# A change to a kernel

A Trainium2 kernel in raw Bass. Each change is traced through the code before it is run; then its result is given, and at the end why.

## The inputs

From the reference program:

~~~python
D_MODEL = 1024
BATCH = 1
SEQ = 256
DEPTH = 1
N_HEADS = 16
N_KV_GROUPS = 4
HEADS_PER_GROUP = N_HEADS // N_KV_GROUPS
D_QK = 96
D_V = 64
CMP_BLOCK = 32
CMP_STRIDE = 16
CMP_HIDDEN = 256
SLC_BLOCK = 64
SLC_TOPN = 16
SLC_QUERY_BLOCK = 64
WINDOW = 512
WIN_QUERY_BLOCK = 128
ATTN_SCALE = D_QK ** -0.5
FORCE_BONUS = 1e6
N_BUCKETS = 32
MAX_DISTANCE = 128
CONV_CHANNELS = D_MODEL
CONV_WIDTH = 31
PEER_HEADS = 8
PEER_NKEYS = 128
PEER_EXPERTS = PEER_NKEYS * PEER_NKEYS
PEER_DQ = 256
PEER_TOPK = 16
PEER_TOKEN_BLOCK = 128
Q_COLS = N_HEADS * D_QK
K_COLS = N_KV_GROUPS * D_QK
V_COLS = N_KV_GROUPS * D_V
NSA_GATE_COLS = 3 * N_HEADS
GLU_COLS = 2 * CONV_CHANNELS
MERGE_COLS = 2 * D_MODEL
IN_SPLITS = (Q_COLS, K_COLS, K_COLS, K_COLS, V_COLS, V_COLS, V_COLS, NSA_GATE_COLS, GLU_COLS, MERGE_COLS)
IN_COLS = sum(IN_SPLITS)
NORM_EPS = 1e-6
NEG_INF = -1e30
kernel_name = 'hybrid_nsa_conformer_peer_block'
~~~

The reference program's inputs, by name, type and shape:

~~~text
x: float32 [1, 256, 1024]
c: float32 [1, 1024]
w_ada: float32 [1, 1024, 6144]
b_ada: float32 [1, 6144]
g_pre_mix: float32 [1, 1024]
g_post_mix: float32 [1, 1024]
g_pre_ffn: float32 [1, 1024]
g_post_ffn: float32 [1, 1024]
rel_table: float32 [32, 16]
w_in: float32 [1, 1024, 7600]
cmp_w1k: float32 [1, 3072, 256]
cmp_w2k: float32 [1, 256, 96]
cmp_pos_k: float32 [1, 32, 96]
cmp_w1v: float32 [1, 2048, 256]
cmp_w2v: float32 [1, 256, 64]
cmp_pos_v: float32 [1, 32, 64]
w_attn_out: float32 [1, 1024, 1024]
conv_w: float32 [1, 31, 1, 1024]
conv_b: float32 [1, 1024]
conv_ln_g: float32 [1, 1024]
conv_ln_b: float32 [1, 1024]
w_conv_out: float32 [1, 1024, 1024]
w_out: float32 [1, 1024, 1024]
peer_wq: float32 [1, 1024, 2048]
peer_subkeys: float32 [1, 8, 2, 128, 128]
peer_u: float32 [1, 16384, 1024]
peer_v: float32 [1, 16384, 1024]
~~~

## The kernel

This version passes the check below. Parts that the changes do not touch are left out, as marked.

~~~python
from contextlib import ExitStack
import numpy as np
import concourse.bass as bass
from concourse import mybir
F32 = mybir.dt.float32
I32 = mybir.dt.int32
U32 = mybir.dt.uint32
ALU = mybir.AluOpType
ACT = mybir.ActivationFunctionType
AX = mybir.AxisListType.X
P = 128
D = 1024
DT = D // P
SEQ = 256
TT = SEQ // P
HEADS = 16
GROUPS = 4
REP = HEADS // GROUPS
DQK = 96
DV = 64
# ... lines 21 to 32 left out
PH = 8
NK = 128
TOPK = 16
# ... lines 36 to 40 left out
RING = 8
ROUND = 8
CH = 4
CPT = NE // CH
HU = 1
SEG = HU * TOPK // CH
UNITS = TT * CPT // SEG
CO_FIRST = 2
CO_STEP = {2: 2, 6: 3, 10: 4, 14: 5, TT * HEADS: 6, TT * HEADS + 1: 7}
T_GLU, T_MERGE, T_QUAD, T_VC, T_V, T_CO, T_AO, T_OUT, T_WQ, TILES = 0, 16, 32, 53, 55, 63, 71, 79, 87, 103
# ... lines 51 to 59 stand in the diff
VHALF = (2 * GROUPS * DV + 3 * HEADS) // 2
def row_places():
    order, place, before, seen = list(range(SOON)), [], [], {}
    for n in range(TT * NE):
        if n == LATE:
            order = list(range(SOON, SLOTS)) + order
# ... lines 66 to 70 left out
    return place, before
PLACE, BEFORE = row_places()
# ... lines 73 to 80 stand in the diff
        last[s] = n
    return place, turn, prior
SLOT, TURN, PRIOR = tile_places()
# ... lines 84 to 87 left out
class Chain:
# ... lines 89 to 94 left out
    def link(self, ins):
        self.eng.wait_ge(self.sem, self.add(ins))
# ... lines 97 to 102 left out
def build(nc, a, out):
    ctx = ExitStack()
    with ctx:
        def sb(name, shape, dt=F32):
            return ctx.enter_context(nc.sbuf_tensor(name, shape, dt))
        def sem(name):
            return ctx.enter_context(nc.semaphore(name))
        ring = sb("ring", [P, RING, D])
# ... lines 111 to 119 left out
        qk = sb("qk", [P, HEADS * SEQ + GROUPS * 3 * SEQ])
        qf = qk[:, 0:HEADS * SEQ]
        qT = qf.rearrange("p (h t) -> p h t", t=SEQ)
        kT_ = qk[:, HEADS * SEQ:]
        kT = kT_.rearrange("p (g b t) -> p g b t", g=GROUPS, b=3)
        subk = kT_[:, D:D + 2 * PH * NK].rearrange("p (m k) -> p m k", k=NK)
        V = sb("V", [P, TT, 2 * GROUPS * DV])
        gates = sb("gates", [P, TT, 3, HEADS])
        upad = upad_.rearrange("p (j t) -> p j t", j=DT)
        y = sb("y", [P, DT, SEQ])
        yf = y[:, :, :].rearrange("p a b -> p (a b)")
        swork = yf[:, 0:512].rearrange("p (m k) -> p m k", k=NK)
        cand = yf[:, 512:1024].rearrange("p (h c) -> p h c", h=2)
        cwork = yf[:, 1024:1536].rearrange("p (h c) -> p h c", h=2)
        oneh = yf[:, 1536:1536 + 2 * TOPK * TOPK].rearrange("p (u e c) -> p u e c", u=2, c=TOPK)
        sig = sb("sig", [P, 2 * DT, SEQ])
        first_ada = [adaw[:, s, :] for s in range(8)] + [sig[:, 4 * s:4 * s + 4, :].rearrange("p a b -> p (a b)") for s in range(4)]
# ... lines 137 to 146 stand in the diff
        kcA, kcB, vcAB = (sc[:, 1024 * i:1024 * i + 1024] for i in range(3))
        ssb = sc[:, :].rearrange("p (t m k) -> p t m k", t=TT, k=NK)
        pair = sb("pair", [P, 2 * D])
# ... lines 150 to 155 stand in the diff
        spare = sb("spare", [P, 2 * D])
        PcT = spare[:, 1024:2048].rearrange("p (u t) -> p u t", u=2)
        htok = spare[0:NCG, 0:512].rearrange("p (u n) -> p u n", u=2)
# ... lines 159 to 166 stand in the diff
        pre = sb("pre", [P, 2 * DT])
        scale1 = sb("scale1", [P, DT])
# ... lines 169 to 187 left out
        Z = sb("Z", [P, 2, 2])
        rz = sb("rz", [P, 2, 2])
        ident = sb("ident", [P, P])
# ... lines 191 to 193 left out
        eps = sb("eps", [P, 1])
        turned = sb("turned", [P, 1])
        ss = sb("ss", [P, 8])
        std = sb("std", [P, 8])
        rstd = sb("rstd", [P, 8])
# ... lines 199 to 215 left out
        pb = ctx.enter_context(nc.psum_tensor("pb", [P, 8, 512], F32))
        s_x, s_c, s_cols, s_tbl, s_oh, s_small = (sem(n) for n in
                                                  ("x_in", "c_in", "cols_in", "table_in", "onehot_in", "small_in"))
        ring_in = [sem(f"ring_in{i}") for i in range(RING)]
        ada_in = [sem(f"ada_in{i}") for i in range(2 * DT)]
        a_xh = sem("a_xhatT")
        ada_more = [sem(f"ada_more{i}") for i in range(8)]
        rev_out, w1_in, sub_in = sem("rev_out"), sem("w1_in"), sem("sub_in")
        tb_in = [sem(f"tb_in{i}") for i in range(2)]
        ring_used, ada_used = sem("ring_used"), sem("ada_used")
        v_sc, v_p, v_pc, a_o = sem("v_sc"), sem("v_p"), sem("v_pc"), sem("a_o")
        g_const, g_rowok, g_chain = sem("g_const"), sem("g_rowok"), sem("g_chain")
        a_c, a_ss, a_std, a_rev = (sem(n) for n in ("a_c", "a_ss", "a_std", "a_rev"))
# ... lines 229 to 231 left out
        a_cexp, a_exp, a_pt, a_pct, a_h2T, a_q, a_wexp = (
            sem(n) for n in ("a_cexp", "a_exp", "a_pt", "a_pct", "a_h2T", "a_q", "a_wexp"))
        a_s = sem("a_s")
        a_turn, a_gl, a_dg = sem("a_turn"), sem("a_gl"), sem("a_dg")
# ... lines 236 to 244 stand in the diff
            sem(n) for n in ("v_cs", "v_csub", "v_mx", "v_m", "v_x2",
                             "v_h2"))
        v_idx, v_wsub, v_cf, v_out = sem("v_idx"), sem("v_wsub"), sem("v_cf"), sem("v_out")
        row_in = [sem(f"row_in{i}") for i in range(SLOTS)]
        v_dot, p_row_used = sem("v_dot"), sem("p_row_used")
        o_done = sem("o_done")
        v_vec, p_vec, a_vec, rows_out, rows_in = (sem(n) for n in ("v_vec", "p_vec", "a_vec", "rows_out", "rows_in"))
# ... lines 252 to 260 left out
            return tt, g * REP + n % REP, g, n % REP, P * (tt + 1)
        NU = TT * HEADS
# ... lines 263 to 270 stand in the diff
                sp.dma_start(first_ada[2 * k + 1], a["w_ada"][DT + k]).then_inc(ada_in[DT + k], 16)
                sp.dma_start(ring[:, k, :], a["w_stream"][k]).then_inc(ring_in[k], 16)
            sp.dma_start(table[0:BUCKETS, :], a["rel_table"]).then_inc(s_tbl, 16)
            sp.dma_start(ohr, a["onehot_rev"]).then_inc(s_oh, 16)
            sp.dma_start(posk[:, :], a["pos_k"]).then_inc(s_small, 16)
            sp.dma_start(posv[:, :], a["pos_v"]).then_inc(s_small, 16)
            sp.dma_start(w2k[:, :, :], a["w2k"]).then_inc(s_small, 16)
            sp.dma_start(w2v[:, :, :], a["w2v"]).then_inc(s_small, 16)
            def load(n):
                sp.wait_ge(ring_used, PRIOR[n] + 1)
                sp.dma_start(ring[:, SLOT[n], :], a["w_stream"][n]).then_inc(ring_in[SLOT[n]], 16)
            for n in range(RING, T_REV):
                load(n)
            sp.wait_ge(a_rev, 1)
            sp.dma_start(rev_dram, revsb[:, 0:REV].unsqueeze(1).broadcast_to((HEADS, COPIES, REV))
                         ).then_inc(rev_out, 16)
            for n in range(T_REV, TILES):
                load(n)
                i = n - T_W1 - 2
                if i == 0:
                    sp.wait_ge(ada_used, 48)
                if 0 <= i < 8:
                    ls = slice(i * CMP_L // 8, (i + 1) * CMP_L // 8)
                    sp.dma_start(w1[:, ls, :], a["w1k"][:, ls, :]).then_inc(w1_in, 16)
            for t in range(TT):
                for hf in range(2):
                    sp.wait_ge(v_out, 2 * t + hf + 1)
                    sp.dma_start(out[t * P:(t + 1) * P, hf * 512:(hf + 1) * 512],
                                 x[:, t, hf * 512:(hf + 1) * 512]).then_inc(o_done, 16)
            sp.wait_ge(o_done, 32 * TT)
        @block.gpsimd
        def _(g):
            g_ch = Chain(g, g_chain)
            g_ch.link(nc.gpsimd.memset(table[BUCKETS:BUCKETS + 1, :], NEG))
            nc.gpsimd.memset(eps[:, :], EPS).then_inc(g_const, 1)
            nc.gpsimd.memset(ones[:, :], 1.0 / D).then_inc(g_const, 1)
            g_ch.link(nc.gpsimd.memset(ident[:, :], 0.0))
            nc.gpsimd.affine_select(out=ident[:, :], in_=ident[:, :], compare_op=ALU.not_equal, fill=1.0, base=0,
                                    pattern=[[-1, P]], channel_multiplier=1).then_inc(g_const, 1)
            nc.gpsimd.iota(iota16[:, :], pattern=[[1, TOPK]], base=0, channel_multiplier=0,
                           allow_small_or_imprecise_dtypes=True).then_inc(g_const, 1)
            nc.gpsimd.memset(tbc[:, 0, :, NFAR:NCMP], NEG).then_inc(g_rowok, 1)
# ... lines 313 to 318 stand in the diff
                    g.dma_start(adaw[:, k, :], a["w_ada"][i * 8 + k]).then_inc(ada_more[k], 16)
            g.wait_ge(a_vec, 1)
# ... lines 321 to 330 left out
                                        [[REV - 1, COPIES], [COPIES * REV, HEADS // 2], [1, SEQ]])).then_inc(tb_in[half], 16)
            g.wait_ge(p_s, NU)
# ... lines 333 to 338 stand in the diff
                            ).then_inc(rows_in, 16)
            g.wait_ge(v_mx, 2 * NU)
            g.wait_ge(v_m, DT)
            for n in range(TT * NE):
# ... lines 343 to 353 stand in the diff
                    out=rowat[PLACE[n]], out_offset=None, in_=a["peer_uv"],
                    in_offset=bass.IndirectOffsetOnAxis(ap=idx[:, c, e:e + 1], axis=0),
                ).then_inc(row_in[PLACE[n]], 16)
        @block.tensor
        def _(pe):
            mm = nc.tensor.matmul
            pe.wait_ge(g_const, 4)
# ... lines 361 to 369 left out
            def column_tile(bank, tile, src, ready=None, count=lambda k: k + 1):
                w = ring[:, SLOT[tile], :]
                pe.wait_ge(ring_in[SLOT[tile]], 16 * TURN[tile])
                for k in range(DT):
                    if ready is not None:
                        pe.wait_ge(ready, count(k))
                    last = mm(pb[:, bank, 0:SEQ], w[:, k * P:(k + 1) * P], src[:, k, :],
                              start=(k == 0), stop=(k == DT - 1))
                last.then_inc(ring_used, 1)
# ... lines 379 to 383 left out
            for k in range(DT):
                pe.wait_ge(ring_in[k], 16)
# ... lines 386 to 389 left out
                last.then_inc(ring_used, 1)
# ... lines 391 to 395 left out
            def token_tile(k, tile, src, banks, width):
                w = ring[:, SLOT[tile], :]
                pe.wait_ge(ring_in[SLOT[tile]], 16 * TURN[tile])
                for t in range(TT):
                    for hf in range(2):
                        last = mm(pb[:, banks[t] + hf, 0:width], src[:, k, t * P:(t + 1) * P],
                                  w[:, hf * width:(hf + 1) * width], start=(k == 0), stop=(k == DT - 1))
                last.then_inc(ring_used, 1)
# ... lines 404 to 491 left out
            def values(gi, piece):
# ... lines 493 to 502 left out
                for b, kb in mine:
                    last = mm(o, V[:, kb, (b * GROUPS + g) * DV:(b * GROUPS + g + 1) * DV],
                              PT[:, gi % 2, b * (tt + 1) + kb, :], start=False, stop=((b, kb) == products[-1]))
                    if (b, kb) == products[-1]:
                        last.then_inc(p_o, 1)
            for n in range(NU + 2):
# ... lines 509 to 518 left out
                if n in CO_STEP:
                    pe.wait_ge(v_cs, min(n // REP + 1, GROUPS * TT))
                    pe.wait_ge(v_zb, CO_STEP[n])
# ... lines 522 to 526 left out
            pe.wait_ge(v_zb, DT)
            pe.wait_ge(a_o, 2 * (GROUPS * TT - 1))
            for j in range(DT):
# ... lines 530 to 545 stand in the diff
                    n = c * CH + e
                    pe.wait_ge(row_in[PLACE[n]], landed(n))
                    pe.wait_ge(a_dg, n + 1)
                    for hf in range(2):
                        last = mm(pb[:, 4 + 2 * t + hf, :], diag[:, c % DEEP, e, :],
# ... lines 551 to 597 stand in the diff
                   ACT.Copy).then_inc(a_xh, 1)
            def evac(n, dst, func):
                act.wait_ge(ring_used, max(n + 1, ROUND))
                fn(dst, pb[:, n if n < ROUND else n % 4, 0:SEQ], func).then_inc(a_evac, 1)
            for n in range(T_MERGE):
                j = n // 2
                if n % 2 == 0:
                    evac(n, upad[:, j, PADT:PADT + SEQ], ACT.Copy)
                else:
                    evac(n, y[:, j, :], ACT.Sigmoid)
                if n == 13:
                    act.wait_ge(p_rev, 1)
                    fn(revsb, pb[0:HEADS, 4, :], ACT.Copy, scale=1.0 / SCALE).then_inc(a_rev, 1)
# ... lines 611 to 616 left out
            for n in range(T_QUAD, T_VC):
                quad, i = divmod(n - T_QUAD, 3)
                act.wait_ge(ring_used, n + 1)
                fn(head_columns(quad, i)[0:DQK, :], pb[0:DQK, n % 4, 0:SEQ], ACT.Copy).then_inc(a_evac, 1)
                fn(head_columns(quad, 3)[i * BLK:(i + 1) * BLK, :], pb[DQK:P, n % 4, 0:SEQ], ACT.Copy).then_inc(a_evac, 1)
            for n in range(T_VC, T_V):
                act.wait_ge(ring_used, n + 1)
                for hf in range(2):
                    for to in range(2):
                        fn(vcT[to * DV:(to + 1) * DV, 2 * (n - T_VC) + hf, :], pb[hf * DV:(hf + 1) * DV, n % 4, 0:SEQ],
                           ACT.Copy).then_inc(a_evac, 1)
            act.wait_ge(p_vec, 1)
            fn(vrow[:, :], pb[0:4 * DT, 7, 256:256 + P], ACT.Copy).then_inc(a_vec, 1)
            act.wait_ge(ring_used, T_CO)
            for t in range(TT):
                fn(V[:, t, 0:VHALF], pb[:, 2 * t, 0:VHALF], ACT.Copy).then_inc(a_v, 1)
                fn(V[:, t, VHALF:512], pb[:, 2 * t + 1, 0:512 - VHALF], ACT.Copy).then_inc(a_v, 1)
# ... lines 634 to 643 left out
            for j in range(DT):
                fn(y[:, j, :], y[:, j, :], ACT.Silu, scale=cols[:, C_LG + j:C_LG + j + 1],
                   bias=cols[:, C_LB + j:C_LB + j + 1]).then_inc(a_z, 1)
# ... lines 647 to 654 left out
            fn(vcv[:, :], pb[0:NCMP, 5, 256:256 + GROUPS * DV], ACT.Copy).then_inc(a_vc, 1)
            def exps(n):
                tt, h, g, hh, keys = unit_keys(n)
                for b in range(2):
                    act.wait_ge(v_mx, 2 * n + b + 1)
                    fn(S[:, n % 4, b, 0:keys], S[:, n % 4, b, 0:keys], ACT.Exp, scale=-1.0, bias=nm[:, n % 2, b:b + 1],
                       accum_out=Z[:, n % 2, b:b + 1]).then_inc(a_exp, 1)
            def probabilities_out(n):
                tt, h, g, hh, keys = unit_keys(n)
                gi = n // REP
                act.wait_ge(p_t, n + 1)
                if gi >= 2 and hh == 0:
                    act.wait_ge(p_o, gi - 1)
                fn(PT[:, gi % 2, 0:2 * (tt + 1), hh * P:(hh + 1) * P],
                   pb[:, 2 + n % 2, 0:2 * P * (tt + 1)].rearrange("p (k t) -> p k t", t=P), ACT.Copy).then_inc(a_pt, 1)
            def attention_out(gi):
                tt, g = group_of(gi)
                act.wait_ge(p_o, gi + 1)
                o = pb[0:DV, 6 + gi % 2, :].rearrange("p (a b t) -> p a b t", b=2, t=P)
                for odd in range(2):
                    fn(hT[odd * DV:(odd + 1) * DV, 2 * g:2 * g + 2, tt * P:(tt + 1) * P], o[:, :, odd, :],
                       ACT.Copy).then_inc(a_o, 1)
            for n in range(NU + 2):
                gi = n // REP
                if n < NU:
                    exps(n)
                    if n % REP == 0:
                        act.wait_ge(v_csub, gi + 1)
                        fn(Sc[:, :, :], Sc[:, :, :], ACT.Exp, scale=SCALE).then_inc(a_cexp, 1)
                if n >= 2:
                    probabilities_out(n - 2)
                if n < NU and n % REP == 3:
                    act.wait_ge(p_ct, gi + 1)
                    if gi >= 2:
                        act.wait_ge(p_o, gi - 1)
                    fn(PcT[0:NCMP, gi % 2, :], pb[0:NCMP, 5, :], ACT.Copy).then_inc(a_pct, 1)
                if n >= 2 * REP + 2 and n % REP == 2:
                    attention_out((n - 2 * REP - 2) // REP)
# ... lines 693 to 715 stand in the diff
            def gelu_next():
                fn(turned[:, :], eps[:, :], ACT.Gelu_apprx_tanh).then_inc(a_turn, 1)
            def coefficients(c):
# ... lines 719 to 721 left out
                for f, (lo, hi) in enumerate(shares_of(c)):
                    act.wait_ge(v_dot, c * CH + hi)
                    fn(gl[:, b, lo:hi], dot[:, b, lo:hi], ACT.Gelu_apprx_tanh).then_inc(a_gl, 1)
# ... lines 725 to 747 stand in the diff
                   accum_out=ss[:, 6 + t:7 + t]).then_inc(a_ss, 1)
                act.wait_ge(a_ss, 3 * TT + t + 1)
                fn(std[:, 6 + t:7 + t], ss[:, 6 + t:7 + t], ACT.Sqrt, scale=1.0 / D, bias=eps[:, :]).then_inc(a_std, 1)
            for c in range(TT * CPT):
                coefficients(c)
# ... lines 753 to 762 stand in the diff
            fn(turned[:, :], eps[:, :], ACT.Sqrt).then_inc(a_turn, 1)
            finish_tile(1)
        @block.vector
        def _(dve):
            V_ = nc.vector
            ch = Chain(dve, v_chain)
            def ada_part(i, landed, n, w=adaw):
                for s in range(8):
                    dve.wait_ge(landed[s], n * 16 + 16)
                    V_.tensor_tensor_reduce(out=w[:, s, :], in0=w[:, s, :], in1=cact, scale=1.0, scalar=0.0,
                                            op0=ALU.mult, op1=ALU.add, accum_out=modst[:, s:s + 1]
# ... lines 774 to 779 stand in the diff
                V_.tensor_scalar(xs[:, t, :], x[:, t, :], rstd[:, t:t + 1], None, ALU.mult).then_inc(v_xs, 1)
            dve.wait_ge(s_cols, 16)
            ch.link(V_.tensor_scalar(scale1[:, :], cols[:, C_BADA + DT:C_BADA + 2 * DT], 1.0, None, ALU.add))
            dve.wait_ge(a_c, 1)
            for k in range(DT):
                for half in range(2):
                    w = first_ada[2 * k + half]
                    dve.wait_ge(ada_in[half * DT + k], 16)
                    V_.tensor_tensor_reduce(out=w, in0=w, in1=cact, scale=1.0, scalar=0.0,
                                            op0=ALU.mult, op1=ALU.add, accum_out=pre[:, half * DT + k:half * DT + k + 1]
# ... lines 790 to 792 left out
                ch.link(V_.scalar_tensor_tensor(out=A1[:, k:k + 1], in0=pre[:, DT + k:DT + k + 1],
                                                scalar=scale1[:, k:k + 1], in1=cols[:, C_GPM + k:C_GPM + k + 1],
                                                op0=ALU.add, op1=ALU.mult))
                dve.wait_ge(a_xh, k // 2 + 1)
# ... lines 797 to 803 stand in the diff
                    dve.wait_ge(a_evac, r * 8 + (2 * jj + 2))
                    u = upad[:, r * 4 + jj, PADT:PADT + SEQ]
                    last = V_.tensor_tensor(u, u, y[:, r * 4 + jj, :], ALU.mult)
                    n = ch.add(last)
                dve.wait_ge(v_chain, n)
                for k in range(TAPS):
                    for jj in range(4):
                        j = r * 4 + jj
                        w = cols[:, bass.ds(j * TAPS + (C_CW + k), 1)]
                        if k == 0:
                            ins = V_.tensor_scalar(y[:, j, :], upad[:, j, 0:SEQ], w, cols[:, bass.ds(j + C_CB, 1)],
                                                   ALU.mult, ALU.add)
                        else:
                            dve.wait_ge(v_chain, n - 3 + (jj if k == TAPS - 1 else 0))
                            ins = V_.scalar_tensor_tensor(out=y[:, j, :], in0=upad[:, j, k:k + SEQ], scalar=w,
                                                          in1=y[:, j, :], op0=ALU.mult, op1=ALU.add)
                        if k < TAPS - 1:
                            n = ch.add(ins)
# ... lines 822 to 829 stand in the diff
                                    in1=cols[:, C_GPF:C_GPF + DT], op0=ALU.add, op1=ALU.mult).then_inc(v_vec, 1)
            V_.tensor_copy(vec4[:, 2, :], mod[:, 24:32]).then_inc(v_vec, 1)
            V_.tensor_tensor(vec4[:, 3, :], mod[:, 40:48], cols[:, C_GOF:C_GOF + DT], ALU.mult).then_inc(v_vec, 1)
            V_.tensor_reduce(tmp[:, 0:SEQ], y[:, :, :].rearrange("p j t -> p t j"), AX, ALU.add).then_inc(v_ys, 1)
            dve.wait_ge(p_mean, 1)
            ch.link(V_.tensor_tensor(y[:, :, :], y[:, :, :],
                                     pb[:, 4, 0:SEQ].unsqueeze(1).broadcast_to((P, DT, SEQ)), ALU.subtract))
            ch.link(V_.tensor_tensor(upad[:, :, 0:SEQ], y[:, :, :], y[:, :, :], ALU.mult))
# ... lines 838 to 856 left out
            V_.tensor_tensor(y[:, :, :], y[:, :, :], stdc[:, :].unsqueeze(1).broadcast_to((P, DT, SEQ)),
                             ALU.mult).then_inc(v_yn, 1)
# ... lines 859 to 861 left out
            def conv_merged(j):
                dve.wait_ge(ring_used, T_CO + j + 1)
                V_.tensor_tensor(upad[:, j, 0:SEQ], pb[:, 2 + j if j < CO_FIRST else 4, 0:SEQ], sig[:, DT + j, :],
                                 ALU.mult).then_inc(v_zb, 1)
# ... lines 866 to 887 left out
            def logits(n):
# ... lines 889 to 892 left out
                for b in range(2):
                    V_.tensor_tensor_reduce(out=S[:, n % 4, b, 0:keys], in0=pb[:, n % 2, b * keys:(b + 1) * keys],
                                            in1=tb[:, h, SEQ - keys:SEQ], scale=-SCALE, scalar=-NEG * 4.0,
                                            op0=ALU.add, op1=ALU.min, accum_out=nm[:, n % 2, b:b + 1]).then_inc(v_mx, 1)
# ... lines 897 to 900 left out
            def gated(n, ready):
                tt, h, g, hh, keys = unit_keys(n)
                dve.wait_ge(v_chain, ready)
                for b in range(2):
                    V_.tensor_scalar(S[:, n % 4, b, 0:keys], S[:, n % 4, b, 0:keys], rz[:, n % 2, b:b + 1],
                                     gates[:, tt, 1 + b, h:h + 1], ALU.mult, ALU.mult).then_inc(v_p, 1)
            def cmp_gated(gi):
# ... lines 908 to 912 left out
                V_.tensor_tensor(Sc[:, :, :], Sc[:, :, :], coefc[:, :].unsqueeze(2).broadcast_to((P, REP, NCMP)),
                                 ALU.mult).then_inc(v_pc, 1)
# ... lines 915 to 929 left out
            dve.wait_ge(p_o, GROUPS * TT)
            for j in range(DT):
                dve.wait_ge(ring_used, T_AO + j + 1)
# ... lines 933 to 961 stand in the diff
                dve.wait_ge(v_chain, n)
# ... lines 963 to 972 left out
            def retrieve(k, part):
# ... lines 974 to 980 stand in the diff
                    ch.add(V_.tensor_copy(i16f[:, :, :], i16[:, :, :]))
                    for h in range(HU):
                        n = ch.add(V_.tensor_tensor(cand[:, h, :].rearrange("p (a b) -> p a b", a=TOPK),
                                                    pair[:, h, 0, :].unsqueeze(2).broadcast_to((P, TOPK, TOPK)),
                                                    pair[:, h, 1, :].unsqueeze(1).broadcast_to((P, TOPK, TOPK)), ALU.add))
                    dve.wait_ge(v_chain, n)
                    top16(HU, lambda h: cand[:, h, :], lambda h: cwork[:, h, :], lambda h: t16[:, h, :],
                          lambda h: p16[:, h * TOPK:(h + 1) * TOPK])
                if part == 2:
                    ch.add(V_.tensor_single_scalar(pa[:, 0, :], p16[:, :], 4, ALU.logical_shift_right))
                    ch.link(V_.tensor_single_scalar(pa[:, 1, :], p16[:, :], TOPK - 1, ALU.bitwise_and))
                    ch.link(V_.tensor_copy(paf[:, :, :], pa[:, :, :]))
                    ch.link(V_.tensor_tensor(oneh, iota16[:, :].unsqueeze(1).unsqueeze(1).broadcast_to((P, 2, TOPK, TOPK)),
                                             paf[:, :, :].unsqueeze(3).broadcast_to((P, 2, TOPK, TOPK)), ALU.is_equal))
                    ch.link(V_.tensor_tensor(oneh, oneh, i16f[:, :, :].unsqueeze(2).broadcast_to((P, 2, TOPK, TOPK)),
                                             ALU.mult))
                    ch.link(V_.tensor_reduce(e12[:, :, :], oneh, AX, ALU.add))
                    V_.scalar_tensor_tensor(out=idx[:, SEG * k:SEG * (k + 1), :].rearrange("p a b -> p (a b)"),
                                            in0=e12[:, 0, :], scalar=float(NK), in1=e12[:, 1, :],
                                            op0=ALU.mult, op1=ALU.add).then_inc(v_idx, 1)
                    V_.tensor_tensor(weights(k), t16[:, :, :], t16[:, :, 0:1].broadcast_to((P, HU, TOPK)),
                                     ALU.subtract).then_inc(v_wsub, 1)
                    dve.wait_ge(v_wsub, k + 1)
# ... lines 1004 to 1006 left out
            def softmax_sum(k):
                w = weights(k)
                dve.wait_ge(a_wexp, k + 1)
                ch.link(V_.tensor_reduce(wsum[:, :], w, AX, ALU.add))
                ch.link(V_.reciprocal(wsum[:, :], wsum[:, :]))
                ch.link(V_.tensor_tensor(w, w, wsum[:, :].unsqueeze(2).broadcast_to((P, HU, TOPK)), ALU.mult))
            dve.wait_ge(g_const, 4)
            def finish_tile(t):
# ... lines 1015 to 1030 stand in the diff
                    softmax_sum(k)
                for f, (lo, hi) in enumerate(shares_of(c)):
                    for s in range(lo, hi):
                        n = c * CH + s
                        u = rowat[PLACE[n]][:, 0:D]
                        dve.wait_ge(row_in[PLACE[n]], landed(n))
                        V_.tensor_tensor_reduce(out=u, in0=u, in1=h2[:, c // CPT, :], scale=1.0,
                                                scalar=0.0, op0=ALU.mult, op1=ALU.add,
                                                accum_out=dot[:, c % DEEP, s:s + 1]).then_inc(v_dot, 1)
# ... lines 1040 to 1047 stand in the diff
def bucket(dist):
    exact = BUCKETS // 2
# ... lines 1050 to 1116 left out
~~~

## The check

Each version is built for the chip and then run in the instruction-level simulator with its race detector on. The run must end, and the outputs must be finite and agree with the reference within bounds. A version can fail by a data race, a semaphore race, a deadlock, NaN or inf, wrong values, a read of memory that it has not written, or a refusal by the build. The simulator fills memory that was never written with NaN and refuses most reads of bytes that still belong to an earlier tile.

## Change 1, to the kernel above

~~~diff
--- before.py
+++ after.py
@@ -51,9 +51,12 @@
 BLK = P - DQK
 EVACS = [1] * T_QUAD + [2] * (T_VC - T_QUAD) + [4] * (T_V - T_VC)
 T_REV, T_W1 = 28, T_V
-M_FIRST = 8
-SOON, SLOTS, LATE = 12, 16, 76
-RING_FREE = 9
+SOON, SLOTS, LATE = 12, 16, 92
+OUT_FREE, QUERY_FREE = 10, 11
+STEPS = [(m, (0,)) for m in range(4)] + [(m, (1,)) for m in range(4)] + [(m, (0, 1)) for m in range(4, 2 * PH)]
+SCORED = [[1 + min(i for i, (mm, ts) in enumerate(STEPS) if mm == m and t in ts) for m in range(2 * PH)]
+          for t in range(TT)]
+EARLY = 10
 DEEP = 4
 C_BADA, C_GPM, C_GOM, C_GPF, C_GOF, C_CB, C_LG, C_LB, C_CW = 0, 48, 56, 64, 72, 80, 88, 96, 104
 NCOLS = C_CW + TAPS * DT
@@ -73,8 +76,8 @@
 def tile_places():
     place, turn, prior, last = [], [], [], {}
     for n in range(TILES):
-        later = n - T_WQ - M_FIRST
-        s = n % RING if later < 0 else (7, 4, 5, 6)[later % 4]
+        m = n - T_WQ
+        s = n % RING if m < 0 else (7, 0, 1, 2, 3, 6)[m] if m < 6 else (7, 0, 1, 6)[(m - 6) % 4]
         place.append(s)
         prior.append(last.get(s, -1))
         turn.append(turn[prior[n]] + 1 if s in last else 1)
@@ -137,10 +140,11 @@
         first_ada += [arena[:, s, :] for s in range(4)]
         h2 = sig[:, 0:8, :].rearrange("p a b -> p (a b)").rearrange("p (t d) -> p t d", t=TT)
         tb = arena[:, 8:12, :].rearrange("p a b -> p (a b)").rearrange("p (h t) -> p h t", h=HEADS)
-        rows = [qf[:, v * D:(v + 1) * D] for v in range(3)] + [V[:, :, :].rearrange("p a b -> p (a b)")]
+        sc = sb("sc", [P, 4096])
+        rows = [sc[:, 2 * D:3 * D], sc[:, 3 * D:4 * D], sig[:, 12:16, :].rearrange("p a b -> p (a b)"),
+                V[:, :, :].rearrange("p a b -> p (a b)")]
         query = qT[:, 0:4, :]
         h2T = qT[:, 4:12, :]
-        sc = sb("sc", [P, 4096])
         xs = sc[:, 0:2048].rearrange("p (t d) -> p t d", t=TT)
         ohr = sc[0:BUCKETS + 1, 2048:2560]
         cact = sc[:, 3072:4096]
@@ -150,6 +154,7 @@
         S = pair[:, :].rearrange("p (u b t) -> p u b t", u=4, b=2)
         revsb = pair[0:HEADS, 0:512]
         junk = sc[:, 0:1024]
+        squares = sig[:, 8:12, :].rearrange("p a b -> p (a b)")
         tmp = pair[:, D:2 * D]
         PT = arena[:, 4:8, :].rearrange("p a b -> p (a b)").rearrange("p (u k t) -> p u k t", u=2, t=512)
         scaled = [tmp, sc[:, 1024:2048]]
@@ -159,8 +164,9 @@
         tbc = spare[:, 512:512 + TT * HEADS * NCMP].rearrange("p (t h n) -> p t h n", t=TT, h=HEADS)
         rowat = [arena[:, 2 * i:2 * i + 2, :].rearrange("p a b -> p (a b)") for i in range(6)]
         rowat += [hT[:, :, :].rearrange("p a b -> p (a b)"), pair[:, :], spare[:, :]]
-        late_rows = [ring[:, 2 * i:2 * i + 2, :].rearrange("p a b -> p (a b)") for i in range(4)]
-        rowat += late_rows[0:2] + [qk[:, 3 * D:5 * D]] + late_rows[2:4] + [qk[:, 5 * D:7 * D], qk[:, 0:2 * D]]
+        ring_rows = [ring[:, 2 * i:2 * i + 2, :].rearrange("p a b -> p (a b)") for i in range(4)]
+        rowat += [qk[:, 3 * D:5 * D], ring_rows[2], ring_rows[1], ring_rows[0], ring_rows[3]]
+        rowat += [qk[:, 5 * D:7 * D], qk[:, 0:2 * D]]
         cols = sb("cols", [P, NCOLS])
         mod = sb("mod", [P, 48])
         modst = sb("modst", [P, 8])
@@ -236,9 +242,9 @@
         p_rev, p_xT, p_mean, p_var, p_hk, p_kc, p_hv, p_vc = (
             sem(n) for n in ("p_rev", "p_xT", "p_mean", "p_var", "p_hk", "p_kc",
                              "p_hv", "p_vc"))
-        p_cs, p_s, p_t, p_ct, p_o, p_h2T, p_sc = (
+        p_cs, p_s, p_t, p_ct, p_o, p_h2T, p_sc, p_out, p_q = (
             sem(n) for n in ("p_cs", "p_s", "p_t", "p_ct", "p_o", "p_h2T",
-                             "p_sc"))
+                             "p_sc", "p_out", "p_q"))
         v_chain, v_xs, v_hT, v_y, v_pos, v_sq, v_yn, v_zb = (
             sem(n) for n in ("v_chain", "v_xs", "v_hT", "v_y", "v_pos", "v_sq", "v_yn", "v_zb"))
         v_cs, v_csub, v_mx, v_m, v_x2, v_h2 = (
@@ -263,8 +269,8 @@
         block = ctx.enter_context(nc.Block())
         @block.sync
         def _(sp):
+            sp.dma_start(cact, a["c"].partition_broadcast(P)).then_inc(s_c, 16)
             sp.dma_start(x[:, :, :], a["x"].rearrange("(t p) d -> p t d", p=P)).then_inc(s_x, 16)
-            sp.dma_start(cact, a["c"].partition_broadcast(P)).then_inc(s_c, 16)
             sp.dma_start(cols[:, :], a["cols"]).then_inc(s_cols, 16)
             for k in range(DT):
                 sp.dma_start(first_ada[2 * k], a["w_ada"][k]).then_inc(ada_in[k], 16)
@@ -313,6 +319,7 @@
             g_ch.link(nc.gpsimd.memset(rowok[:, :], 1.0))
             nc.gpsimd.affine_select(out=rowok[:, :], in_=rowok[:, :], compare_op=ALU.is_ge, fill=0.0,
                                     base=-(CMP_L - 1), pattern=[[0, 1]], channel_multiplier=1).then_inc(g_rowok, 1)
+            g.wait_ge(ring_in[ROUND - 1], 16)
             for i in range(2, 6):
                 for k in range(8):
                     g.wait_ge(ada_used, i * 8 + k - 7)
@@ -333,6 +340,8 @@
             g.dma_start(subk, a["subkeys"]).then_inc(sub_in, 16)
             g.wait_ge(rows_out, 16)
             for v in range(4):
+                if v == 2:
+                    g.wait_ge(v_zb, DT)
                 if v == 3:
                     g.wait_ge(p_o, GROUPS * TT)
                 g.dma_start(rows[v], rows_dram[v * DT:(v + 1) * DT].rearrange("j p -> (j p)").partition_broadcast(P)
@@ -343,11 +352,13 @@
                 c, e = divmod(n, CH)
                 if n % (SEG * CH) == 0:
                     g.wait_ge(v_idx, n // (SEG * CH) + 1)
-                if n == RING_FREE:
+                if n == OUT_FREE:
+                    g.wait_ge(ring_used, T_WQ)
+                if n == QUERY_FREE:
                     g.wait_ge(ring_used, T_WQ + 5)
                 if n == LATE:
                     g.wait_ge(ring_used, TILES)
-                    g.wait_ge(p_sc, 2 * PH)
+                    g.wait_ge(p_sc, len(STEPS))
                 if BEFORE[n][0]:
                     g.wait_ge(p_row_used, BEFORE[n][1] + 1)
                 nc.gpsimd.indirect_dma_start(
@@ -530,16 +541,24 @@
                 if j >= 4:
                     pe.wait_ge(v_m, j - 3)
                 column_tile(wide_bank[j % 4], T_AO + j, hT, ready=None if j else a_o, count=attention_landed)
-            for k in range(DT):
-                pe.wait_ge(v_m, k + 1)
-                token_tile(k, T_OUT + k, y, (2, 4), 512)
-            pe.wait_ge(v_h2, TT)
-            for j in range(DT):
-                for t in range(TT):
-                    o = (j % 2) * SEQ + t * P
-                    last = nc.tensor.transpose(pb[:, 2 + j // 2, o:o + P], h2[:, t, j * P:(j + 1) * P], ident[:, :])
-                if j % 2:
-                    last.then_inc(p_h2T, 1)
+            def out_part(t, k):
+                tile = T_OUT + k
+                if t == 0:
+                    pe.wait_ge(v_m, k + 1)
+                    pe.wait_ge(ring_in[SLOT[tile]], 16 * TURN[tile])
+                for hf in range(2):
+                    last = mm(pb[:, 2 + 2 * t + hf, :], y[:, k, t * P:(t + 1) * P],
+                              ring[:, SLOT[tile], hf * 512:(hf + 1) * 512], start=(k == 0), stop=(k == DT - 1))
+                return last
+            def h2_transposes(t):
+                pe.wait_ge(v_h2, t + 1)
+                if t:
+                    pe.wait_ge(a_h2T, 2)
+                for j in range(DT):
+                    last = nc.tensor.transpose(pb[:, 6 + j // 4, (j % 4) * P:(j % 4 + 1) * P],
+                                               h2[:, t, j * P:(j + 1) * P], ident[:, :])
+                    if j % 4 == 3:
+                        last.then_inc(p_h2T, 1)
             def expert_chunk(c):
                 t, i = divmod(c, CPT)
                 for e in range(CH):
@@ -551,47 +570,71 @@
                                   rowat[PLACE[n]][:, D + hf * 512:D + (hf + 1) * 512],
                                   start=(i == 0 and e == 0), stop=False, skip_group_check=True)
                     last.then_inc(p_row_used, 1)
-            pe.wait_ge(a_h2T, 4)
-            pe.wait_ge(sub_in, 16)
-            def subkey_scores(m):
-                pe.wait_ge(a_q, m + 1)
-                if m >= 2:
-                    pe.wait_ge(a_s, m - 1)
-                for t in range(TT):
-                    last = mm(pb[:, 2 + m % 2, t * NK:(t + 1) * NK], query[:, m % 4, t * P:(t + 1) * P],
+            def subkey_scores(i):
+                m, ts = STEPS[i]
+                pe.wait_ge(a_q, i + 1)
+                if i >= 2:
+                    pe.wait_ge(a_s, i - 1)
+                for t in ts:
+                    last = mm(pb[:, 2 + i % 2, t * NK:(t + 1) * NK], query[:, m % 4, t * P:(t + 1) * P],
                               subk[:, m, :], start=True, stop=True)
                 last.then_inc(p_sc, 1)
-            def query_columns(m):
-                if m >= 2:
-                    pe.wait_ge(a_q, m - 1)
-                column_tile(m % 2, T_WQ + m, h2T)
-            for m in range(M_FIRST):
-                query_columns(m)
-                if m == 1:
-                    subkey_scores(0)
-                    subkey_scores(1)
-                if m > 2:
-                    subkey_scores(m - 1)
-            subkey_scores(M_FIRST - 1)
+            def query_columns(i):
+                m, ts = STEPS[i]
+                if i >= 2:
+                    pe.wait_ge(a_q, i - 1)
+                if len(ts) == TT:
+                    column_tile(i % 2, T_WQ + m, h2T)
+                    return
+                pe.wait_ge(ring_in[SLOT[T_WQ + m]], 16 * TURN[T_WQ + m])
+                for k in range(DT):
+                    last = mm(pb[:, i % 2, 0:P], ring[:, SLOT[T_WQ + m], k * P:(k + 1) * P],
+                              h2T[:, k, ts[0] * P:(ts[0] + 1) * P], start=(k == 0), stop=(k == DT - 1))
+                last.then_inc(ring_used if ts[0] else p_q, 1)
+            for k in range(DT):
+                last = out_part(0, k)
+            last.then_inc(p_out, 1)
+            for k in range(4):
+                out_part(1, k).then_inc(ring_used, 1)
+            h2_transposes(0)
+            pe.wait_ge(a_h2T, 2)
+            pe.wait_ge(sub_in, 16)
+            query_columns(0)
+            query_columns(1)
+            subkey_scores(0)
+            subkey_scores(1)
+            for k in range(4, DT):
+                out_part(1, k).then_inc(ring_used, 1)
+            query_columns(2)
+            query_columns(3)
+            subkey_scores(2)
+            subkey_scores(3)
+            h2_transposes(1)
+            pe.wait_ge(a_h2T, 4)
+            for i in range(4, EARLY):
+                query_columns(i)
+                if i > 4:
+                    subkey_scores(i - 1)
+            subkey_scores(EARLY - 1)
             for c in range(TT * CPT):
                 expert_chunk(c)
-                m = M_FIRST + c // 2
-                if m < 2 * PH:
+                i = EARLY + c // 2
+                if i < len(STEPS):
                     if c % 2 == 0:
-                        query_columns(m)
+                        query_columns(i)
                     else:
-                        subkey_scores(m)
+                        subkey_scores(i)
         @block.scalar
         def _(act):
             fn = nc.scalar.activation
-            act.wait_ge(s_x, 16)
-            for t in range(TT):
-                fn(xs[:, t, :], x[:, t, :], ACT.Square, accum_out=ss[:, t:t + 1]).then_inc(a_ss, 1)
-            act.wait_ge(a_ss, TT)
-            act.wait_ge(g_const, 4)
-            fn(std[:, 0:TT], ss[:, 0:TT], ACT.Sqrt, scale=1.0 / D, bias=eps[:, :]).then_inc(a_std, 1)
             act.wait_ge(s_c, 16)
             fn(cact, cact, ACT.Silu).then_inc(a_c, 1)
+            act.wait_ge(g_const, 4)
+            fn(turned[:, :], eps[:, :], ACT.Sqrt).then_inc(a_turn, 1)
+            act.wait_ge(s_x, 16)
+            fn(xs[:, 0, :], x[:, 0, :], ACT.Square, accum_out=ss[:, 0:1]).then_inc(a_ss, 1)
+            act.wait_ge(a_ss, TT)
+            fn(std[:, 0:TT], ss[:, 0:TT], ACT.Sqrt, scale=1.0 / D, bias=eps[:, :]).then_inc(a_std, 1)
             for b in range(4):
                 act.wait_ge(p_xT, b + 1)
                 fn(y[:, 2 * b:2 * b + 2, :], pb[:, 4 + b, :].rearrange("p (a t) -> p a t", a=2),
@@ -693,23 +736,25 @@
             for gi in range(GROUPS * TT - 2, GROUPS * TT):
                 attention_out(gi)
             fn(turned[:, :], eps[:, :], ACT.Sqrt).then_inc(a_turn, 1)
-            act.wait_ge(ring_used, T_WQ)
-            for t in range(TT):
+            def out_norm(t):
                 if t:
-                    act.wait_ge(v_sc, 1)
-                fn(junk, pb[:, 2 + 2 * t:4 + 2 * t, :].rearrange("p a b -> p (a b)"), ACT.Square,
+                    act.wait_ge(ring_used, T_WQ)
+                else:
+                    act.wait_ge(p_out, 1)
+                fn(squares, pb[:, 2 + 2 * t:4 + 2 * t, :].rearrange("p a b -> p (a b)"), ACT.Square,
                    accum_out=ss[:, 2 + t:3 + t]).then_inc(a_ss, 1)
-                act.wait_ge(a_ss, TT + t + 1)
-            fn(std[:, 2:4], ss[:, 2:4], ACT.Sqrt, scale=1.0 / D, bias=eps[:, :]).then_inc(a_std, 1)
-            for t in range(TT):
+                act.wait_ge(a_ss, TT + 2 * t + 1)
+                fn(std[:, 2 + t:3 + t], ss[:, 2 + t:3 + t], ACT.Sqrt, scale=1.0 / D, bias=eps[:, :]).then_inc(a_std, 1)
+            def ffn_norm(t):
                 act.wait_ge(v_x2, t + 1)
-                fn(junk, x[:, t, :], ACT.Square, accum_out=ss[:, 4 + t:5 + t]).then_inc(a_ss, 1)
-                act.wait_ge(a_ss, 2 * TT + t + 1)
-            fn(std[:, 4:6], ss[:, 4:6], ACT.Sqrt, scale=1.0 / D, bias=eps[:, :]).then_inc(a_std, 1)
-            for b in range(4):
-                act.wait_ge(p_h2T, b + 1)
-                fn(h2T[:, 2 * b:2 * b + 2, :], pb[:, 2 + b, :].rearrange("p (a t) -> p a t", a=2),
-                   ACT.Copy).then_inc(a_h2T, 1)
+                fn(squares, x[:, t, :], ACT.Square, accum_out=ss[:, 4 + t:5 + t]).then_inc(a_ss, 1)
+                act.wait_ge(a_ss, TT + 2 * t + 2)
+                fn(std[:, 4 + t:5 + t], ss[:, 4 + t:5 + t], ACT.Sqrt, scale=1.0 / D, bias=eps[:, :]).then_inc(a_std, 1)
+            def h2_out(t):
+                for b in range(2):
+                    act.wait_ge(p_h2T, 2 * t + b + 1)
+                    fn(h2T[:, 4 * b:4 * b + 4, t * P:(t + 1) * P], pb[:, 6 + b, :].rearrange("p (a t) -> p a t", a=4),
+                       ACT.Copy).then_inc(a_h2T, 1)
             def unit_exp(k):
                 act.wait_ge(v_wsub, k + 1)
                 fn(wgt[:, SEG * k:SEG * (k + 1), :], wgt[:, SEG * k:SEG * (k + 1), :], ACT.Exp).then_inc(a_wexp, 1)
@@ -725,23 +770,41 @@
                     act.wait_ge(v_cf, c + f + 1)
                     for s in range(lo, hi):
                         fn(diag[:, b, s, :], ident[:, :], ACT.Copy, scale=cf[:, b, s:s + 1]).then_inc(a_dg, 1)
-            def score_out(m):
-                act.wait_ge(p_sc, m + 1)
-                fn(ssb[:, :, m, :], pb[:, 2 + m % 2, 0:TT * NK].rearrange("p (t k) -> p t k", t=TT),
+            def score_out(i):
+                m, ts = STEPS[i]
+                act.wait_ge(p_sc, i + 1)
+                fn(ssb[:, ts[0]:ts[-1] + 1, m, :],
+                   pb[:, 2 + i % 2, ts[0] * NK:(ts[-1] + 1) * NK].rearrange("p (t k) -> p t k", k=NK),
                    ACT.Copy).then_inc(a_s, 1)
-            def query_out(m):
-                act.wait_ge(ring_used, T_WQ + m + 1)
-                fn(query[:, m % 4, :], pb[:, m % 2, 0:SEQ], ACT.Copy).then_inc(a_q, 1)
-            for m in range(M_FIRST):
-                query_out(m)
-                if m == 1:
-                    score_out(0)
-                    score_out(1)
-                if m > 2:
-                    score_out(m - 1)
-                if m == M_FIRST - 2:
+            def query_out(i):
+                m, ts = STEPS[i]
+                if ts == (0,):
+                    act.wait_ge(p_q, i + 1)
+                else:
+                    act.wait_ge(ring_used, T_WQ + m + 1)
+                fn(query[:, m % 4, ts[0] * P:(ts[-1] + 1) * P], pb[:, i % 2, 0:len(ts) * P], ACT.Copy).then_inc(a_q, 1)
+            out_norm(0)
+            ffn_norm(0)
+            h2_out(0)
+            query_out(0)
+            query_out(1)
+            score_out(0)
+            score_out(1)
+            out_norm(1)
+            query_out(2)
+            ffn_norm(1)
+            query_out(3)
+            score_out(2)
+            score_out(3)
+            h2_out(1)
+            for i in range(4, EARLY):
+                query_out(i)
+                if i > 4:
+                    score_out(i - 1)
+                if i == EARLY - 2:
                     unit_exp(0)
-            score_out(M_FIRST - 1)
+                    gelu_next()
+            score_out(EARLY - 1)
             def finish_tile(t):
                 act.wait_ge(p_row_used, NE * (t + 1))
                 fn(junk, pb[:, 4 + 2 * t:6 + 2 * t, :].rearrange("p a b -> p (a b)"), ACT.Square,
@@ -753,10 +816,11 @@
                 if c % SEG == 0 and c // SEG + 1 < UNITS:
                     unit_exp(c // SEG + 1)
                     gelu_next()
-                if c % 2 and M_FIRST + c // 2 < 2 * PH:
-                    query_out(M_FIRST + c // 2)
-                if c % 2 == 0 and 0 < c and M_FIRST + c // 2 <= 2 * PH:
-                    score_out(M_FIRST + c // 2 - 1)
+                i = EARLY + c // 2
+                if c % 2 and i < len(STEPS):
+                    query_out(i)
+                if c % 2 == 0 and 0 < c and i <= len(STEPS):
+                    score_out(i - 1)
                 if c == CPT + 2:
                     finish_tile(0)
                     gelu_next()
@@ -774,6 +838,9 @@
                                             ).then_inc(ada_used, 1)
                 dve.wait_ge(ada_used, i * 8 + 8)
                 ch.link(V_.tensor_tensor(mod[:, bass.ds(i * 8, 8)], modst[:, :], cols[:, bass.ds(i * 8 + C_BADA, 8)], ALU.add))
+            dve.wait_ge(s_x, 16)
+            V_.tensor_tensor_reduce(out=xs[:, 1, :], in0=x[:, 1, :], in1=x[:, 1, :], scale=1.0, scalar=0.0,
+                                    op0=ALU.mult, op1=ALU.add, accum_out=ss[:, 1:2]).then_inc(a_ss, 1)
             dve.wait_ge(a_std, 1)
             ch.link(V_.reciprocal(rstd[:, 0:TT], std[:, 0:TT]))
             for t in range(TT):
@@ -797,7 +864,6 @@
                 V_.tensor_scalar(hT[:, k, :], y[:, k, :], A1[:, k:k + 1], shift[:, k:k + 1],
                                  ALU.mult, ALU.add).then_inc(v_hT, 1)
             ch.link(V_.memset(upad[:, :, 0:PADT], 0.0))
-            ada_part(2, ada_more, 0)
             with dve.Fori(0, 2) as r:
                 ch.enter(r, 4 * TAPS + 4 - 4 + 1)
                 for jj in range(4):
@@ -822,8 +888,9 @@
                         elif jj == 3:
                             ins.then_inc(v_y, 1)
                 dve.wait_ge(v_y, r + 1)
-                ada_part(r + 3, ada_more, r + 1)
+                ada_part(r + 2, ada_more, r)
             ch.leave(2)
+            ada_part(4, ada_more, 2)
             ada_part(5, ada_more, 3)
             V_.tensor_tensor(vec4[:, 0, :], mod[:, 16:24], cols[:, C_GOM:C_GOM + DT], ALU.mult).then_inc(v_vec, 1)
             V_.scalar_tensor_tensor(out=vec4[:, 1, :], in0=mod[:, 32:40], scalar=1.0,
@@ -933,29 +1000,25 @@
                 ch.link(V_.tensor_tensor(tmp[:, 0:SEQ], pb[:, wide_bank[j % 4], 0:SEQ], sig[:, j, :], ALU.mult))
                 V_.tensor_tensor(y[:, j, :], tmp[:, 0:SEQ], upad[:, j, 0:SEQ], ALU.add).then_inc(v_m, 1)
                 dve.wait_ge(v_m, j + 1)
-            dve.wait_ge(ring_used, T_WQ)
-            dve.wait_ge(rows_in, 64)
-            for t in (1, 0):
-                if t == 0:
-                    dve.wait_ge(a_ss, TT + 1)
+            def token_norms(t):
+                dve.wait_ge(a_ss, TT + 2 * t + 1)
                 V_.tensor_tensor(scaled[t], pb[:, 2 + 2 * t:4 + 2 * t, :].rearrange("p a b -> p (a b)"), rows[0],
                                  ALU.mult).then_inc(v_sc, 1)
-            dve.wait_ge(v_sc, 2)
-            dve.wait_ge(a_std, 2)
-            ch.link(V_.reciprocal(rstd[:, 2:4], std[:, 2:4]))
-            for t in range(TT):
+                dve.wait_ge(v_sc, 2 * t + 1)
+                dve.wait_ge(a_std, 2 * t + 2)
+                ch.link(V_.reciprocal(rstd[:, 2 + t:3 + t], std[:, 2 + t:3 + t]))
                 V_.scalar_tensor_tensor(out=x[:, t, :], in0=scaled[t], scalar=rstd[:, 2 + t:3 + t], in1=x[:, t, :],
                                         op0=ALU.mult, op1=ALU.add).then_inc(v_x2, 1)
-            for t in range(TT):
                 dve.wait_ge(v_x2, t + 1)
                 V_.tensor_tensor(scaled[t], x[:, t, :], rows[1], ALU.mult).then_inc(v_sc, 1)
-            dve.wait_ge(v_sc, 2 + TT)
-            dve.wait_ge(a_std, 3)
-            ch.link(V_.reciprocal(rstd[:, 4:6], std[:, 4:6]))
-            for t in range(TT):
+                dve.wait_ge(v_sc, 2 * t + 2)
+                dve.wait_ge(a_std, 2 * t + 3)
+                ch.link(V_.reciprocal(rstd[:, 4 + t:5 + t], std[:, 4 + t:5 + t]))
                 V_.scalar_tensor_tensor(out=h2[:, t, :], in0=scaled[t], scalar=rstd[:, 4 + t:5 + t], in1=rows[2],
                                         op0=ALU.mult, op1=ALU.add).then_inc(v_h2, 1)
-            dve.wait_ge(v_h2, TT)
+                dve.wait_ge(v_h2, t + 1)
+            dve.wait_ge(rows_in, 64)
+            token_norms(0)
             def top16(n_rows, src, work, vals, idxs):
                 for m in range(n_rows):
                     n = ch.add(V_.max(vals(m)[:, 0:8], src(m)))
@@ -974,7 +1037,7 @@
                 t, q = divmod(k, CPT // SEG)
                 pair = v16[:, :, :].rearrange("p (h c) k -> p h c k", c=2)
                 if part == 0:
-                    dve.wait_ge(a_s, 2 * HU * (q + 1))
+                    dve.wait_ge(a_s, max(SCORED[t][2 * HU * q:2 * HU * (q + 1)]))
                     top16(2 * HU, lambda m: ssb[:, t, 2 * HU * q + m, :], lambda m: swork[:, m, :],
                           lambda m: v16[:, m, :], lambda m: i16[:, m, :])
                 if part == 1:
@@ -1015,16 +1078,18 @@
                 dve.wait_ge(a_ss, 3 * TT + t + 1)
                 ch.link(V_.tensor_tensor(scaled[1], pb[:, 4 + 2 * t:6 + 2 * t, :].rearrange("p a b -> p (a b)"),
                                          rows[3], ALU.mult))
-                dve.wait_ge(a_std, 4 + t)
+                dve.wait_ge(a_std, 6 + t)
                 ch.link(V_.reciprocal(rstd[:, 6 + t:7 + t], std[:, 6 + t:7 + t]))
                 for hf in range(2):
                     cs = slice(hf * 512, (hf + 1) * 512)
                     V_.scalar_tensor_tensor(out=x[:, t, cs], in0=scaled[1][:, cs], scalar=rstd[:, 6 + t:7 + t],
                                             in1=x[:, t, cs], op0=ALU.mult, op1=ALU.add).then_inc(v_out, 1)
                 dve.wait_ge(v_out, 2 * (t + 1))
-            for k in range(2):
-                for part in range(3):
-                    retrieve(k, part)
+            for part in range(3):
+                retrieve(0, part)
+            token_norms(1)
+            for part in range(3):
+                retrieve(1, part)
             for c in range(TT * CPT):
                 k, b = divmod(c, SEG)
                 if b == 0:
@@ -1040,8 +1105,8 @@
                     dve.wait_ge(a_gl, c + f + 1)
                     V_.tensor_tensor(cf[:, c % DEEP, lo:hi], gl[:, c % DEEP, lo:hi], wgt[:, c, lo:hi],
                                      ALU.mult).then_inc(v_cf, 1)
-                if b < 3 and k + 2 < UNITS:
-                    retrieve(k + 2, b)
+                if b and k + 2 < UNITS:
+                    retrieve(k + 2, b - 1)
                 if c == CPT + 3:
                     finish_tile(0)
             finish_tile(1)
~~~

### Trace

1. Hunks in order.
   - Constants: `LATE` 92, `OUT_FREE` 10, `QUERY_FREE` 11, `STEPS`, `SCORED`, `EARLY` 10.
   - `tile_places`: ring slots for query tiles.
   - Buffers: `rows` moves to `sc[2048:4096]`, `sig[12:16]` and V. `squares` is `sig[8:12]`. `rowat` is reordered.
   - Semaphores: `p_out` and `p_q` are new.
   - Sync: `c` is loaded before `x`.
   - GpSimd: new waits on `ring_in[7]`, `v_zb`, `ring_used` and `p_sc`.
   - PE: the output projection is split by token tile (banks 2,3 and 4,5), h2 transposes go to banks 6,7, and the query and score steps are split.
   - ACT: the first square of tile 1 moves to DVE, norms are per tile, and `score_out`/`query_out` go by step.
   - DVE: `token_norms(t)`, with `retrieve(0)` placed before `token_norms(1)`; ada parts are shifted; `retrieve` waits by `SCORED`.

2. Steps. `STEPS` has 4+4+12 = 20 entries. Steps 0..3 are m 0..3 for t=0, steps 4..7 are m 0..3 for t=1, and steps 8..19 are m 4..15 for both. Steps 0..3 increment `p_q`, because `ts[0]` is 0; steps 4..7 increment `ring_used`. `query_out(i)` waits `p_q` i+1, or `ring_used` T_WQ+m+1. For step 4 that is 88, the first increment after the eight of `out_part(1, k)`. The counts agree.

3. Ring slots. Tiles 79..86 sit in slots 7,0,1,2,3,4,5,6. Tiles 87..92 take 7,0,1,2,3,6. Tile 87 waits `ring_used` 80, given by `out_part(1, 0)`, and tile 90 waits 83, given by `out_part(1, 3)`. So the four early parts free the tiles of the four early steps and no cycle appears. Tile 93 goes to slot 7, prior tile 87, released by step 4. Row 10 is slots 4,5 (tiles 84,85), guarded by `ring_used` 87. Row 11 is slots 2,3 (tiles 90,91), guarded by 92. Slots 0,1,6,7 wait for TILES. Closed.

4. Shared `a_ss`. ACT adds one for tile 0 and DVE adds one for tile 1; `act.wait_ge(a_ss, TT)` needs both, so neither can meet it alone. Then 3,4 (tile 0), 5,6 (tile 1) and 7,8 (finish) match TT+2t+1, TT+2t+2 and 3*TT+t+1. `a_std` is 1, then 2..5, then 6 and 7, which matches `6 + t`. Closed.

5. Are rows 0 and 1 in `sc[2048:4096]` overwritten by scores before use? `ssb` with t=1 starts at column 2048. Its first write is `score_out(4)`, after `h2_out(1)`, which needs `p_h2T` 3, which needs `v_h2` 2, the end of `token_norms(1)`. Closed. `scaled[1]` is `sc[1024:2048]`, which is `ssb` t=0, m 8..15, written from step 12 on; also later. `scaled[0]` is in `pair`, which gathers fill only after `v_idx` 1, after `token_norms(0)`; closed.

6. `cact` in `sc[3072:4096]` is last read by `ada_part(5, ...)`, before the DVE logits. The row loads follow `g.wait_ge(p_s, NU)` and `rows_out`, which follows `v_vec` and `a_vec`. `sig[12:16]` is last read in `conv_merged`, guarded by `v_zb` DT. `squares` is first written after `p_out`, which follows `v_m` 8. Closed on printed lines.

7. PSUM. Tile 0 output in banks 2,3 is read by ACT (`a_ss` 3) and then by DVE, which waits for it. PE overwrites bank 2 in `subkey_scores(0)` after `a_h2T` 2, hence after `v_h2` 1. Banks 4,5 are read by ACT (`a_ss` 5), then DVE; experts write them after `a_h2T` 4. Banks 6,7 are reused in `h2_transposes(1)` after `a_h2T` 2. The Trainium skill's PSUM page requires keeping two engines off one bank and quadrant; these waits do so.

8. y. Before, retrieval followed `dve.wait_ge(ring_used, T_WQ)`, so every output matmul had finished with y. That wait is removed from DVE. Now PE issues:
   - `out_part(0, 0..7)`, then `out_part(1, 0..3)`;
   - h2 transposes, query steps 0 and 1, `subkey_scores(0)` and `(1)`;
   - `for k in range(4, DT): out_part(1, k)`, reading `y[:, k, t * P:(t + 1) * P]`.

   In flat columns `y[:, k, 128:256]` is 256k+128 to 256k+255. That gives 1152..1279 for k=4, 1664..1791 for k=6 and 1920..2047 for k=7.

9. Which DVE writes land there? `swork` is yf 0..511 (k 0,1) and `cand` 512..1023 (k 2,3). `cwork` is 1024..1535, of which head 0 takes 1024..1279 (k 4). `oneh` is 1536..2047 (k 6,7). DVE now runs `token_norms(0)` and then `retrieve(0, part)` for parts 0..2.

10. What orders them? Part 0 waits `a_s` at `max(SCORED[0][0:2])` = 2. That comes from `score_out(1)`, after `p_sc` 2, after `subkey_scores(1)`. It covers `out_part(1, 0..3)`, earlier on PE whose matmuls complete in order. So `swork` and `cand` are safe. `out_part(1, 4..7)` is issued after that point and is not covered.

11. Is there a later wait before the y writes? Part 1 copies `i16f`, builds `cand`, waits `v_chain`, and calls `top16(..., cwork[:, h, :], ...)`. Part 2 has `ch.link` calls only, then `ch.link(V_.tensor_tensor(oneh, ...))`, a plain write over 1536..2047. `v_chain` is DVE's own semaphore. The next DVE wait that depends on the last output matmuls is `dve.wait_ge(a_ss, TT + 2 * t + 1)` in `token_norms(1)`, since `out_norm(1)` waits `ring_used` T_WQ; it comes after `retrieve(0, 2)`.

12. Does the reverse direction order them, PE waiting for DVE? PE has no wait between `subkey_scores(1)` and `out_part(1, 4)`, since with t=1 neither `v_m` nor `ring_in` is waited. So PE reads of y k=6,7 and the DVE write of `oneh` are unordered. The body of `top16` is left out, but `oneh` alone suffices. The Trainium skill's overview says the engines run in parallel and order themselves only through semaphores. PE may well finish first in time, which would keep the values right, but no semaphore states it.

13. Remaining places. `ada_part(r + 2, ada_more, r)` with r=0,1, then parts 4 and 5 with 2 and 3, keep the counts 16..64. GpSimd's wait on `ring_in[7]` 16 is met by the first load only; the second needs `ring_used` 8. Row 9 is qk 3072..5119, clear of `h2T` (1024..3071) and `subk` (5120..7167). Rows 14 and 15 wait `p_sc` 20. No other fault shows.

14. Weighing: counts, slots, banks and the moved rows all close. The one fault is that `retrieve(0)` scratch in y is written while `out_part(1, 4..7)` may still read y. Missing ordering holds on every schedule, so the race detector should report SBUF y between PE and DVE. The forecast is a data race; the remaining doubt is whether PE being ahead in simulated time hides it.

Verdict before the run: it fails with a data race (chance of passing: 9 in 100).

### Result

The version failed with a data race.

~~~text
RaceCondition: Single-core race (core 0)
WRITE(y) without proper synchronization with prior op READ(y) which is PE instruction #958, but this WRITE is only synchronized with PE instructions through #956.
Prior Instruction I-2778 :  PE Matmult out=[dt.float32@pb_set+2560:[[4096, 128], [1, 512]]] in=[dt.float32@ring_set+3584:[[8192, 128], [1, 512]], dt.float32@y_set+1152:[[2048, 128], [1, 128]]] start_tensor_calc=False stop_tensor_calc=False tile_size=(128, 128) tile_position=(0, 0)  update:S[ring_used]++1
Current Instruction I-7966 : DVE MatchReplace out=[dt.float32@y_set+1024:[[2048, 128], [1, 256]]] in=[dt.float32@t16_set:[[16, 128], [1, 8]], dt.float32@y_set+512:[[2048, 128], [1, 256]]] imm_value=-3e+38  update:S[v_chain]++1
~~~

## Trying a fix

Step 12 found it. DVE `MatchReplace` writes `y` 1024..1279, step 9's `cwork`; PE #958 reads 1152..1279 for `out_part(1, 4)`, and DVE is synchronized only through #956. Waiting for `ring_used` at `T_WQ` before retrieval part 1 covers `cwork` and `oneh`.

~~~diff
--- before.py
+++ after.py
@@ -1087,4 +1087,6 @@
                 dve.wait_ge(v_out, 2 * (t + 1))
             for part in range(3):
+                if part == 1:
+                    dve.wait_ge(ring_used, T_WQ)
                 retrieve(0, part)
             token_norms(1)
~~~

`out_part(1, 7)` raises `ring_used` to 87, so the wait orders all output reads of `y` before `cwork` and `oneh` are written. Part 0 writes only columns 0..255, already covered through `a_s`. PE reaches 87 without another DVE wait after `subkey_scores(1)`, so no cycle appears. Counts and space stay the same. The remaining doubt is a second fault in the per-tile reordering or a left-out line. Chance of passing: 84 in 100.

The patched version passed the check.

The run confirms that the reported race is gone and that no second fault showed; the patched version was not run on a chip. The wait cures the fault. It holds parts 1 and 2 of `retrieve(0, part)` until `out_part(1, 7)`, so the `i16f` copy and `cand`, which do not touch columns still being read, lose their overlap with `out_part(1, 4..7)`. Part 0 keeps its overlap.

## Why change 1 failed

The deciding rule, from the Trainium skill's overview and borne out by the message, is that engines are ordered only by semaphores. Before change 1 the scratch lay in `y` as well, but `dve.wait_ge(ring_used, T_WQ)` stood ahead of all retrieval. A chip lacks the missing order too: wrong sums would follow if DVE got ahead, which was not run.

The trace in hindsight. Steps 8 to 12 decided it: the removed `ring_used` wait, the scratch columns, and the reach of `a_s` 2. Step 12 leaned on `oneh`, a later unordered write on DVE; the detector stopped at `cwork` first.

Step 11 says falsely that part 2 has `ch.link` calls only before `oneh`: its first call is `ch.add`. Neither call waits for PE, so the finding stands. Step 1 is false in two details: it lists `p_sc` among GpSimd's new waits, but that wait stood there before and only its count changes, and it lists V among the places to which `rows` moves, but `rows[3]` was in V already. Neither bears on the race. Step 6 is headed for printed lines, yet the link from `v_vec` to `a_vec` runs through PE lines left out, so its closing partly rests on them. Step 12's remark that PE may finish first in time was a guess.

The result settles step 14's doubt: the detector reports missing order.

To carry over. When a change splits a matmul stage and lets another engine start after its first part, take each scratch buffer aliasing the stage's operands and check that the wait left on the writing engine covers the last read of those columns, especially where a whole-stage wait was removed.
